# Retiming of the norm-factor DRAM round trip, and reordering of the query low-rank GEMMs in the work plan

A Trainium2 kernel in Tile, reviewed for correctness before it was run.

## The reference

~~~python
import math
import jax, jax.numpy as jnp
from jax import lax
import numpy as np
D_MODEL = 1024
BATCH = 1
SEQ = 512
DEPTH = 2
N_META = 16
POOL_WIDTH = D_MODEL // 2
POOL_WINDOWS = (2, 4, 8, 16)
POOL_GROUPS = len(POOL_WINDOWS)
POOL_GROUP_DIM = POOL_WIDTH // POOL_GROUPS
N_HEADS = 8
QK_NOPE_DIM = 64
QK_ROPE_DIM = 32
QK_HEAD_DIM = QK_NOPE_DIM + QK_ROPE_DIM
V_HEAD_DIM = 64
MLA_WIDTH = N_HEADS * V_HEAD_DIM
KV_LORA_RANK = 256
Q_LORA_RANK = 768
ROPE_THETA = 10000.0
NORM_EPS = 1e-6
Q_BLOCK = 128
MASK_VALUE = -1e30
IN_SPLITS = (POOL_WIDTH, POOL_WIDTH, Q_LORA_RANK, KV_LORA_RANK, QK_ROPE_DIM, MLA_WIDTH, D_MODEL, D_MODEL)
D_IN = sum(IN_SPLITS)
IN_SPLIT_POINTS = tuple(int(v) for v in np.cumsum(IN_SPLITS)[:-1])
kernel_name = "hybrid_pool_mla_gated_trunk"
def rmsnorm(x, gain):
    xf = x.astype(jnp.float32)
    inv = lax.rsqrt(jnp.mean(xf * xf, axis=-1, keepdims=True) + NORM_EPS)
    return (xf * inv * gain.astype(jnp.float32)).astype(x.dtype)
def apply_rope(x, pos):
    half = x.shape[-1] // 2
    inv_freq = ROPE_THETA ** (-jnp.arange(half, dtype=jnp.float32) / half)
    ang = pos.astype(jnp.float32)[..., None] * inv_freq
    cos = jnp.cos(ang)[:, :, None, :]
    sin = jnp.sin(ang)[:, :, None, :]
    xf = x.astype(jnp.float32)
    x1, x2 = xf[..., :half], xf[..., half:]
    return jnp.concatenate([x1 * cos - x2 * sin, x2 * cos + x1 * sin], axis=-1).astype(x.dtype)
def pool_mix(u, w_group, scale):
    B, L, _ = u.shape
    ug = u.reshape(B, L, POOL_GROUPS, POOL_GROUP_DIM).astype(jnp.float32)
    csum = jnp.cumsum(ug, axis=1)
    t1 = jnp.arange(1, L + 1, dtype=jnp.float32)
    means = []
    for g, w in enumerate(POOL_WINDOWS):
        s = csum[:, :, g]
        lag = jnp.pad(s, ((0, 0), (w, 0), (0, 0)))[:, :L]
        cnt = jnp.minimum(t1, float(w))[None, :, None]
        means.append((s - lag) / cnt)
    mixed = (jnp.stack(means, axis=2) - ug).astype(u.dtype)
    y = jnp.einsum('blgc,gcd->blgd', mixed, w_group)
    return y.reshape(B, L, POOL_WIDTH) * scale
def causal_block_attention(q, k, v):
    B, L = q.shape[0], q.shape[1]
    pad_front = (-N_META) % Q_BLOCK
    pad_back = (-(L + pad_front)) % Q_BLOCK
    padw = ((0, 0), (pad_front, pad_back), (0, 0), (0, 0))
    q, k, v = jnp.pad(q, padw), jnp.pad(k, padw), jnp.pad(v, padw)
    n_blocks = q.shape[1] // Q_BLOCK
    scale = 1.0 / math.sqrt(QK_HEAD_DIM)
    outs = []
    for i in range(n_blocks):
        q0 = i * Q_BLOCK
        kend = q0 + Q_BLOCK
        s = jnp.einsum('bqhd,bkhd->bhqk', q[:, q0:kend], k[:, :kend]).astype(jnp.float32) * scale
        qi = jnp.arange(q0, kend)[:, None]
        ki = jnp.arange(kend)[None, :]
        valid = (ki <= qi) & (ki >= pad_front)
        s = jnp.where(valid, s, MASK_VALUE)
        p = jax.nn.softmax(s, axis=-1).astype(v.dtype)
        outs.append(jnp.einsum('bhqk,bkhd->bqhd', p, v[:, :kend]))
    o = jnp.concatenate(outs, axis=1)
    return o[:, pad_front:pad_front + L]
def mla(c_q_raw, c_kv_raw, k_rope_raw, pos, g_qa, g_kva, w_q_b, w_kv_b, g_qn, g_kn):
    B, L, _ = c_q_raw.shape
    c_q = rmsnorm(c_q_raw, g_qa)
    c_kv = rmsnorm(c_kv_raw, g_kva)
    q = (c_q @ w_q_b).reshape(B, L, N_HEADS, QK_HEAD_DIM)
    kv = (c_kv @ w_kv_b).reshape(B, L, N_HEADS, QK_NOPE_DIM + V_HEAD_DIM)
    k_nope, v = kv[..., :QK_NOPE_DIM], kv[..., QK_NOPE_DIM:]
    k_pe = jnp.broadcast_to(k_rope_raw[:, :, None, :], (B, L, N_HEADS, QK_ROPE_DIM))
    k = jnp.concatenate([k_nope, k_pe], axis=-1)
    q = rmsnorm(q, g_qn)
    k = rmsnorm(k, g_kn)
    q = jnp.concatenate([q[..., :QK_NOPE_DIM], apply_rope(q[..., QK_NOPE_DIM:], pos)], axis=-1)
    k = jnp.concatenate([k[..., :QK_NOPE_DIM], apply_rope(k[..., QK_NOPE_DIM:], pos)], axis=-1)
    o = causal_block_attention(q, k, v)
    return o.reshape(B, L, MLA_WIDTH)
def setup_inputs(seed: int = 0) -> dict:
    key = jax.random.key(seed)
    ks = jax.random.split(key, 18)
    f32 = jnp.float32
    def nrm(k, shape, scale):
        return jax.random.normal(k, shape, f32) * scale
    def gain(k, shape):
        return 1.0 + 0.02 * jax.random.normal(k, shape, f32)
    x = jax.random.normal(ks[0], (BATCH, SEQ, D_MODEL), f32)
    offset = jax.random.randint(ks[1], (BATCH, 1), 0, 4096, dtype=jnp.int32)
    positions = offset + jnp.arange(SEQ, dtype=jnp.int32)[None, :]
    return {
        "x": x,
        "positions": positions,
        "meta_tokens": nrm(ks[2], (N_META, D_MODEL), 1.0),
        "norm_gain": gain(ks[3], (DEPTH, D_MODEL)),
        "w_in": nrm(ks[4], (DEPTH, D_MODEL, D_IN), D_MODEL ** -0.5),
        "pool_w_group": nrm(ks[5], (DEPTH, POOL_GROUPS, POOL_GROUP_DIM, POOL_GROUP_DIM), POOL_GROUP_DIM ** -0.5),
        "pool_scale": gain(ks[6], (DEPTH, POOL_WIDTH)),
        "pool_w_up": nrm(ks[7], (DEPTH, POOL_WIDTH, D_MODEL), POOL_WIDTH ** -0.5),
        "q_a_norm_gain": gain(ks[8], (DEPTH, Q_LORA_RANK)),
        "kv_a_norm_gain": gain(ks[9], (DEPTH, KV_LORA_RANK)),
        "w_q_b": nrm(ks[10], (DEPTH, Q_LORA_RANK, N_HEADS * QK_HEAD_DIM), Q_LORA_RANK ** -0.5),
        "w_kv_b": nrm(ks[11], (DEPTH, KV_LORA_RANK, N_HEADS * (QK_NOPE_DIM + V_HEAD_DIM)), KV_LORA_RANK ** -0.5),
        "q_norm_gain": gain(ks[12], (DEPTH, QK_HEAD_DIM)),
        "k_norm_gain": gain(ks[13], (DEPTH, QK_HEAD_DIM)),
        "mla_w_up": nrm(ks[14], (DEPTH, MLA_WIDTH, D_MODEL), MLA_WIDTH ** -0.5),
        "w_out": nrm(ks[15], (DEPTH, D_MODEL, D_MODEL), (D_MODEL * 2 * DEPTH) ** -0.5),
    }
def reference(x, positions, meta_tokens, norm_gain, w_in, pool_w_group, pool_scale, pool_w_up,
              q_a_norm_gain, kv_a_norm_gain, w_q_b, w_kv_b, q_norm_gain, k_norm_gain, mla_w_up, w_out):
    B = x.shape[0]
    meta = jnp.broadcast_to(meta_tokens[None].astype(x.dtype), (B, N_META, D_MODEL))
    h_res = jnp.concatenate([meta, x], axis=1)
    meta_pos = jnp.broadcast_to(jnp.arange(N_META, dtype=jnp.int32)[None], (B, N_META))
    pos = jnp.concatenate([meta_pos, positions + N_META], axis=1)
    for l in range(DEPTH):
        h = rmsnorm(h_res, norm_gain[l])
        proj = h @ w_in[l]
        u_pool, z_pool, c_q, c_kv, k_rope, z_mla, g_pool, g_mla = jnp.split(proj, IN_SPLIT_POINTS, axis=-1)
        y_pool = (pool_mix(u_pool, pool_w_group[l], pool_scale[l]) * jax.nn.silu(z_pool)) @ pool_w_up[l]
        o_mla = mla(c_q, c_kv, k_rope, pos, q_a_norm_gain[l], kv_a_norm_gain[l], w_q_b[l], w_kv_b[l],
                    q_norm_gain[l], k_norm_gain[l])
        y_mla = (o_mla * jax.nn.silu(z_mla)) @ mla_w_up[l]
        merged = jax.nn.sigmoid(g_pool) * y_pool + jax.nn.sigmoid(g_mla) * y_mla
        h_res = h_res + merged @ w_out[l]
    return h_res[:, N_META:]
_drawn_inputs = setup_inputs
def setup_inputs(seed=0):
    import zlib
    import numpy as np
    out = dict(_drawn_inputs(seed))
    spreads = {}
    factors = {'meta_tokens': 3.559,
     'norm_gain': 8.0,
     'pool_scale': 8.0,
     'q_a_norm_gain': 8.0,
     'kv_a_norm_gain': 8.0,
     'q_norm_gain': 8.0,
     'k_norm_gain': 8.0}
    for name, (base, spread) in spreads.items():
        noise = np.random.default_rng([zlib.crc32(name.encode()), seed]).standard_normal(out[name].shape)
        drawn = base * np.exp(spread * noise) if base else spread * noise
        out[name] = __import__('jax').numpy.asarray(drawn.astype(out[name].dtype))
    for name, factor in factors.items():
        out[name] = (out[name] * factor).astype(out[name].dtype)
    return out
~~~

## The kernel before

This version passed the check below.

Parts that the change does not touch are left out, as marked.

~~~python
import math
from contextlib import ExitStack
import numpy as np
import concourse.bass as bass
import concourse.tile as tile
from concourse import mybir
from concourse._compat import with_exitstack
F32 = mybir.dt.float32
F32R = mybir.dt.float32r
BF16 = mybir.dt.bfloat16
I32 = mybir.dt.int32
AF = mybir.ActivationFunctionType
ALU = mybir.AluOpType
AX = mybir.AxisListType
AP = bass.AP
P = 128
DEPTH = 2
D = 1024
SEQ = 512
NM = 16
T = SEQ + NM
HALF = T // 2
W = 528
WU = 544
H = 8
QK = 96
EPS = 1e-6
NEG = -1e30
TWO_PI = 2.0 * math.pi
SWAP = [i ^ 16 for i in range(32)]
MAGIC = float(1.5 * 2.0 ** 23)
MT_CKV = 0
MT_U = 2
MT_ZP = 6
MT_CQ = 10
MT_GP = 16
MT_ZM = 24
MT_GM = 28
C_ID, C_MASK = 0, 128
C_IK, C_IR = 256, 288
C_KPE, C_CQ, C_ADD = 308, 324, 340
C_MM, C_VBD, C_INVF, C_CNT = 356, 372, 380, 381
N_CONST = 445
G_H, G_CKV, G_CQ, G_QN, G_QR, G_KN, G_KR, G_PS = 0, 8, 10, 16, 17, 18, 19, 20
N_GAIN = 24
FILL = (2950.0, 2850.0)
RESERVE = ("gm5", "gm5")
LAG = 2000.0
BATCH = 8
SPL = 240
WARM = 10
def cut(v, bits):
    m, e = math.frexp(v)
    return math.ldexp(math.floor(math.ldexp(m, bits)), e - bits)
PI_A = cut(TWO_PI, 10)
PI_B = cut(TWO_PI - PI_A, 10)
PI_C = float(np.float32(TWO_PI - PI_A - PI_B))
@with_exitstack
def trunk(ctx, tc, xT, pos, win, wkr, wqb, wkb, wvb, wgr, wpu, wmu, wout, gains, const, yT):
    nc = tc.nc
    pe, act, dve, gp, sp = nc.tensor, nc.scalar, nc.vector, nc.gpsimd, nc.sync
    cp = ctx.enter_context(tc.tile_pool(name="cp", bufs=1))
    sl = ctx.enter_context(tc.tile_pool(name="sl", bufs=1))
    wp = ctx.enter_context(tc.tile_pool(name="wp", bufs=2))
    tp = ctx.enter_context(tc.tile_pool(name="tp", bufs=2))
    sm = ctx.enter_context(tc.tile_pool(name="sm", bufs=1))
    dp = ctx.enter_context(tc.tile_pool(name="dp", bufs=1, space=bass.MemoryType.DRAM))
    pp = ctx.enter_context(tc.tile_pool(name="pp", bufs=1, space=bass.MemoryType.PSUM))
    uid = [0]
    def nm(s):
        uid[0] += 1
        return f"{s}_{uid[0]}"
    def slot(tag, dt=F32, bufs=1, w=W):
        return sl.tile([P, w], dt, tag=tag, name=nm(tag), bufs=bufs)
    def tmp(w=W):
        return tp.tile([P, w], F32, tag="tmp", name=nm("tmp"), bufs=3)
    def sqt():
        return tp.tile([P, HALF], F32, tag="sq", name=nm("sq"), bufs=14)
    def mmt():
        return pp.tile([P, 512], F32, tag="mm", name=nm("mm"), bufs=4)
    def sct():
        return pp.tile([P, 512], F32, tag="S", name=nm("S"), bufs=3)
    FULL = [(0, HALF), (HALF, T)]
    XTOK = [(NM, T)]
    cst = cp.tile([P, N_CONST], F32, name="cst")
    gn = cp.tile([P, DEPTH * N_GAIN], F32, name="gn")
    xb = cp.tile([P, 8, W], F32, name="xb")
    early = []
    def fetch(src, n, raw, eng):
        eng.dma_start(raw[:, :n], src)
        return raw
    def rawt():
        return wp.tile([P, 512], F32, tag="raw", name=nm("raw"), bufs=3)
    early.append(fetch(win[0, MT_CKV, :, 0:512], 512, slot("rinv"), act))
    sp.dma_start(gn, gains)
    for k0, k1, m, c in ((0, 1, 1, 0), (1, 2, None, 0), (2, 4, 0, 1), (4, 6, 1, 1), (6, 8, None, 0)):
        sp.dma_start(xb[:, k0:k1, :T], xT[:, k0:k1, :])
        if m is not None:
            early.append(fetch(win[0, MT_CKV + m, :, 512 * c:512 * c + 512], 512, rawt(), sp))
    xt = [xb[:, k] for k in range(8)]
    sp.dma_start(cst, const)
    warm = cp.tile([P, 1], F32, name="warm")
    gp.memset(warm, 0.0)
    act.activation(warm, warm, AF.Copy)
    posb = slot("u3", I32)
    sp.dma_start(posb[:, :T], pos.partition_broadcast(P))
    ident = cst[:, C_ID:C_ID + P]
    ones = cp.tile([P, P], F32, name="ones")
    dve.memset(ones, 1.0)
    wps = pp.tile([P, 512], F32, tag="o", name="wps", bufs=1)
    for i in range(WARM):
        pe.matmul(wps[:, 0:P], ones, ones, start=True, stop=True)
    maskw = cp.tile([P, 512], BF16, name="maskw")
    gp.memset(maskw[:, :512 - P], 0.0)
    dve.tensor_copy(maskw[:, 512 - P:], cst[:, C_MASK:C_MASK + P])
    identr = cp.tile([P, P], F32R, name="identr")
    dve.tensor_copy(identr, ident)
    tcos = cp.tile([P, T], F32, name="tcos")
    tsin = cp.tile([P, T], F32, name="tsin")
    qhl = [[cp.tile([P, T], F32R, name=f"qhl{i}{j}") for j in range(2)] for i in range(2)]
    for j in range(2):
        gp.memset(qhl[0][j][96:128, :].bitcast(F32), 0.0)
        gp.memset(qhl[1][j][32:64, :].bitcast(F32), 0.0)
    vt = cp.tile([P, 4, H, P], F32R, name="vt")
    class Gemm:
        def __init__(self, name, src, width, evac=None, xs=None, segs=None, body=None, gain=None):
            self.name, self.src, self.width, self.alloc = name, src, width, mmt
            self.evac, self.xs, self.segs, self.body, self.gain = evac, xs, segs, body, gain
    loads = [0]
    def wload(src, n, gain):
        raw = early.pop(0) if early else fetch(src, n, rawt(), sp)
        loads[0] += 1
        pool, th, tl, nb = (tp, "th", "tl", 2) if loads[0] <= 2 else (wp, "whi", "wlo", 3)
        if gain is not None:
            v = raw[:, :n].rearrange("p (k m) -> p k m", k=8)
            dve.tensor_mul(v, v, gain.unsqueeze(2).to_broadcast([P, 8, n // 8]))
            return raw, None
        hi = pool.tile([P, W if pool is tp else 512], F32R, tag=th, name=nm("whi"), bufs=nb)
        lo = pool.tile([P, W if pool is tp else 512], F32R, tag=tl, name=nm("wlo"), bufs=nb)
        act.activation(hi[:, :n], raw[:, :n], AF.Copy)
        dve.tensor_sub(lo[:, :n], raw[:, :n], hi[:, :n].bitcast(F32))
        return hi, lo
    def mm3(out, wh, wl, xh, xl, start, stop):
        pe.matmul(out, wh, xh, start=start, stop=False)
        pe.matmul(out, wh, xl, start=False, stop=False)
        pe.matmul(out, wl, xh, start=False, stop=stop)
    plan = []
    done = set()
    def stream():
        flat = [(g_, c) for g_ in plan for c in range(0, g_.width, 512)]
        flat[1], flat[2] = flat[2], flat[1]
# ... lines 152 to 159 left out
        for i, (g_, c) in enumerate(flat):
# ... lines 161 to 166 left out
            else:
                xs = g_.xs()
                K = len(xs)
# ... lines 170 to 209 left out
    def fill(ns, limit):
        if due[0] is None:
            due[0] = clk[0]
        due[0] += ns
        while clk[0] < due[0] and limit not in done and step():
            pass
    def fill_now(ns):
        end = clk[0] + ns
        while clk[0] < end and step():
            pass
    def split(hi, lo, src, a, b):
        act.activation(hi[:, a:b], src, AF.Copy)
        dve.tensor_sub(lo[:, a:b], src, hi[:, a:b].bitcast(F32))
    def behind(ins, other):
        tc.add_manual_dep(ins.ins, other.ins.name,
                          mybir.DependencyInfo(mybir.DependencyClass.Sync, mybir.DependencyReason.DATA))
    def newton(y, a, t):
        dve.tensor_single_scalar(y.bitcast(I32), a.bitcast(I32), 1, op=ALU.logical_shift_right)
        dve.tensor_scalar(y.bitcast(I32), y.bitcast(I32), -1.0, float(0x5F3759DF), op0=ALU.mult, op1=ALU.add)
        dve.tensor_scalar(a, a, -0.5, None, op0=ALU.mult)
        for _ in range(3):
            dve.tensor_mul(t, y, y)
            dve.tensor_mul(t, t, a)
            dve.scalar_tensor_tensor(out=y, in0=t, scalar=1.5, in1=y, op0=ALU.add, op1=ALU.mult)
    def tables():
        ang, k = tmp()[:, :T], tmp()[:, :T]
        dve.tensor_scalar(ang, posb[:, :T], float(NM), None, op0=ALU.add)
        dve.tensor_scalar(ang, ang, cst[:, C_INVF:C_INVF + 1], None, op0=ALU.mult)
        dve.tensor_scalar(k, ang, 1.0 / TWO_PI, MAGIC, op0=ALU.mult, op1=ALU.add)
        dve.tensor_scalar(k, k, -MAGIC, None, op0=ALU.add)
        for c in (PI_A, PI_B, PI_C):
            dve.scalar_tensor_tensor(out=ang, in0=k, scalar=-c, in1=ang, op0=ALU.mult, op1=ALU.add)
        dve.tensor_scalar(ang, ang, 3.1415925, -3.1415925, op0=ALU.min, op1=ALU.max)
        act.activation(tcos, ang, AF.Sin, scale=0.5)
        act.activation(tsin, ang, AF.Sin)
        dve.tensor_mul(tcos, tcos, tcos)
        dve.tensor_scalar(tcos, tcos, -2.0, 1.0, op0=ALU.mult, op1=ALU.add)
    scr = dp.tile([P, 8, SEQ], F32, name="scr")
    ndr = [[dp.tile([1, T], F32, name=f"ndr{l}{i}") for i in range(2)] for l in range(DEPTH)]
    kdr = [[dp.tile([4, T], F32, name=f"kdr{l}{s}") for s in range(2)] for l in range(DEPTH)]
    hbuf = [(slot(f"hh{k}", F32R), slot(f"hl{k}", F32R)) for k in range(8)]
    class Layer:
        def __init__(self, l):
            self.l, self.last = l, l == DEPTH - 1
            self.XS = XTOK if self.last else FULL
            self.x0 = NM if self.last else 0
            self.xt = xt if l == 0 else [None] * 8
            self.hs, self.us, self.zps = hbuf, [None] * 4, [None] * 4
            self.cs, self.cqs, self.ys, self.am = [None] * 2, [None] * 6, [None] * 4, [None] * 8
            self.kn, self.qn, self.zms, self.ogs = [None] * 4, [None] * 4, [None] * 4, [None] * 4
            self.qr, self.qf = [None] * 2, [None] * 2
            self.gms, self.mg, self.xr, self.vw = [None] * 8, [None] * 8, [None] * 8, []
            self.csq, self.xsq = [None] * 2, [None] * 8
            self.sq, self.nsq, self.asq = [], [0, 0], 0
            self.st = self.acc = self.inv = self.cinv = self.kraw = self.kp = None
        def g(self, c):
            return gn[:, self.l * N_GAIN + c:self.l * N_GAIN + c + 1]
        def split_h(self, k):
            gk, x = self.g(G_H + k), self.xt[k]
            hh, hl = self.hs[k]
            act.activation(hh[:, :T], x[:, :T], AF.Copy, scale=gk)
            dve.scalar_tensor_tensor(out=hl[:, :T], in0=x[:, :T], scalar=gk, in1=hh[:, :T].bitcast(F32),
                                     op0=ALU.mult, op1=ALU.subtract)
        def square_x(self, k):
            self.xsq[k] = slot(f"cq{4 + k}" if k < 4 else f"q{k}")
            act.activation(self.xsq[k][:, :T], self.xt[k][:, :T], AF.Square)
        def norm_sums(self):
            fill_now(2600)
            ps = [mmt(), mmt()]
            for t, r, start, stop in [(self.xsq[k], 0, k == 0, k == 7) for k in range(6)] + [
                    (self.csq[0], 32, True, False), (self.xsq[6], 0, False, False),
                    (self.xsq[7], 0, False, True), (self.csq[1], 32, False, True)]:
                for s, (a, b) in enumerate(FULL):
                    r_ = r + 64 * s
                    mm = pe.matmul(ps[s][r_:r_ + 32, :HALF], ones[:, 0:32], t[:, a:b], start=start, stop=stop,
                                   tile_position=(0, r_))
                    if t is not self.csq[1]:
                        behind(mm, self.csq_last)
            sums = tmp()
            rep = sm.tile([64, 8, NM], F32, tag="rep", name=nm("rep"))
            for s, (a, b) in enumerate(FULL):
                act.activation(sums[0:64, a:b], ps[s][64 * s:64 * s + 64, :HALF], AF.Copy)
            dve.tensor_copy(rep, sums[0:64, 0:NM].unsqueeze(1).to_broadcast([64, 8, NM]))
            fill_now(2600)
            ps = mmt()[:, 0:165].rearrange("p (j c) -> p j c", c=33)
            for j in range(4):
                pe.transpose(ps[:, j, :], sums[0:33, NM + P * j:NM + P * (j + 1)], ident[0:33, 0:33])
            pe.transpose(ps[:, 4, :], rep[0:33].rearrange("p a b -> p (a b)"), ident[0:33, 0:33])
            na = sm.tile([P, 2, 5], F32, tag="na2", name=nm("na2"))
            nt = sm.tile([P, 2, 5], F32, tag="nt2", name=nm("nt2"))
            self.ninv = ny = sm.tile([P, 2, 5], F32, tag="ny2", name=nm("ny2"))
            self.eps = sm.tile([P, 5], F32, tag="eps", name=nm("eps"))
            dve.tensor_scalar(na[:, 0, :], ps[:, :, 0], 1.0 / D, EPS, op0=ALU.mult, op1=ALU.add)
            dve.tensor_scalar(self.eps, na[:, 0, :], EPS, None, op0=ALU.mult)
            dve.scalar_tensor_tensor(out=na[:, 1, :], in0=ps[:, :, 32], scalar=1.0 / 256, in1=self.eps,
                                     op0=ALU.mult, op1=ALU.add)
            newton(ny, na, nt)
            self.inv, self.cinv = slot("rinv"), slot("cq9")
            for i, d in enumerate((self.inv, self.cinv)):
                row = ndr[self.l][i]
                sp.dma_start(row[0, NM:T].rearrange("(j p) -> p j", p=P), ny[:, i, 0:4])
                sp.dma_start(row[0, 0:NM].rearrange("(p j) -> p j", j=1), ny[0:NM, i, 4:5])
            for i, d in enumerate((self.inv, self.cinv)):
                sp.dma_start(d[:, 0:T], ndr[self.l][i].partition_broadcast(P))
            self.st = [sct(), sct()]
        def rows(self, v, n, out):
            kt1, kt2 = mmt(), mmt()
            pe.transpose(kt1[0:n, 0:NM], v[0:NM, 4, :], ident[0:NM, 0:NM])
            for j in range(3):
                pe.transpose(kt1[0:n, NM + P * j:NM + P * (j + 1)], v[:, j, :], ident)
            pe.transpose(kt2[0:n, 0:P], v[:, 3, :], ident)
            c1 = NM + 3 * P
            act.activation(out[0:n, 0:c1], kt1[0:n, 0:c1], AF.Copy)
            act.activation(out[0:n, c1:T], kt2[0:n, 0:P], AF.Copy)
        def ev_ckv(self, m):
            def ev(ps, a, b):
                if a == 0:
                    self.cs[m] = (slot("kh", F32R, bufs=2), slot("kl", F32R, bufs=2))
                    self.csq[m] = slot(f"q{2 * m}")
                ch, cl = self.cs[m]
                gc = self.g(G_CKV + m)
                act.activation(ch[:, a:b], ps, AF.Copy, scale=gc)
                dve.scalar_tensor_tensor(out=cl[:, a:b], in0=ps, scalar=gc, in1=ch[:, a:b].bitcast(F32),
                                         op0=ALU.mult, op1=ALU.subtract)
                self.csq_last = act.activation(self.csq[m][:, a:b], ps, AF.Square)
            return ev
        def kr_body(self, _, w):
            for a, b in FULL:
                ps = mmt()
                for k in range(8):
                    g = 32 * (k % 4)
                    pe.matmul(ps[g:g + 32, :b - a], w[0][:, 32 * k:32 * k + 32], self.xt[k][:, a:b],
                              start=k < 4, stop=k >= 4, tile_position=(0, g))
                self.ev_kr(ps[:, :b - a], a, b)
                yield 9 * (b - a) / 2.4
        def ev_kr(self, ps, a, b):
            n = b - a
            if a == 0:
                self.kraw = slot("kn3")
                self.kp = slot("kp")
            t = tmp()
            act.activation(t[:, :n], ps, AF.Copy)
            for g in (32, 64, 96):
                dve.tensor_add(t[0:32, :n], ps[g:g + 32, :], t[0:32, :n])
            def rest():
                dve.tensor_mul(t[:, :n], t[:, :n], self.inv[:, a:b])
                gp.tensor_copy(t[64:96, :n], t[0:32, :n])
                q = sqt()
                made = act.activation(q[:, :n], t[:, :n], AF.Square)
                self.stat(q[:, :n], a, b, C_KPE, made)
                kr = self.kraw[:, a:b]
                act.activation(kr, t[:, :n], AF.Copy, scale=self.g(G_KR))
                self.rope(self.kp[:, a:b], kr, a, b)
            after(LAG, rest)
        def stat(self, q, a, b, c, made):
            for s, (fa, fb) in enumerate(FULL):
                a0, b0 = max(a, fa), min(b, fb)
                if a0 < b0:
                    self.sq.append((s, a0 - fa, b0 - fa, q[:, a0 - a:b0 - a], c, made))
                    self.asq += 1
                    if self.asq % BATCH == 0:
                        after(LAG, self.stat_go)
        def stat_go(self):
            batch, self.sq = self.sq[:BATCH], self.sq[BATCH:]
            for k, (s, a, b, q, c, made) in enumerate(batch):
                n = self.nsq[s]
                self.nsq[s] += 1
                g = 32 * s + 64 * (n % 2)
                mm = pe.matmul(self.st[s][g:g + 16, a:b], cst[:, c:c + 16], q, start=n < 2, stop=n >= 10,
                               tile_position=(0, g))
                if k < len(batch) - 1:
                    behind(mm, batch[-1][5])
        def rope(self, out, src, a, b):
            n = b - a
            t = tmp()
            dve.stream_shuffle(t[:, :n], src, SWAP)
            dve.tensor_mul(t[:, :n], t[:, :n], tsin[:, a:b])
            gp.tensor_mul(src, src, tcos[:, a:b])
            gp.tensor_add(out, src, t[:, :n])
        def ev_u(self, m):
            def ev(ps, a, b):
                if a == 0:
                    self.us[m] = slot(f"u{m}", w=WU)
                    if not self.last:
                        gp.memset(self.us[m][:, 0:NM], 0.0)
                dve.tensor_mul(self.us[m][:, NM + a:NM + b], ps, self.inv[:, a:b])
            return ev
        def ev_silu(self, dst, tag, m):
            def ev(ps, a, b):
                if a == self.x0:
                    dst[m] = slot(f"{tag}{m}") if tag == "u" else xb[:, m]
                d = dst[m][:, a:b]
                t = tmp()
                dve.scalar_tensor_tensor(out=d, in0=ps, scalar=0.5, in1=self.inv[:, a:b],
                                         op0=ALU.mult, op1=ALU.mult)
                act.activation(t[:, :b - a], d, AF.Tanh)
                dve.scalar_tensor_tensor(out=d, in0=t[:, :b - a], scalar=1.0, in1=d, op0=ALU.add, op1=ALU.mult)
            return ev
        def mix(self, m):
            u, x0 = self.us[m], self.x0
            s = u
            for e in range(m + 1):
                w = 1 << e
# ... lines 413 to 423 left out
            self.ys[m] = (slot(f"u{m}", F32R), tp.tile([P, W], F32R, tag=t, name=nm(t), bufs=2))
# ... lines 425 to 432 left out
        def ev_cq(self, m):
            def ev(ps, a, b):
                if a == self.x0:
                    self.cqs[m] = (slot(f"cq{2 * m}", F32R), slot(f"cq{2 * m + 1}", F32R))
                ch, cl = self.cqs[m]
                gc = self.g(G_CQ + m)
# ... lines 439 to 476 left out
        def v_body(self, k, w):
# ... lines 478 to 481 left out
            self.vb = sm.tile([96, 512], F32R, tag="vb", name=nm("vb"))
# ... lines 483 to 543 left out
        def qk_stats(self):
            fill_now(LAG + 100)
            while self.sq:
                self.stat_go()
# ... lines 548 to 555 left out
            for r, s, a, b in spans:
                g, o_ = 32 * s, HALF * s
                act.activation(sts[0:r, a:b], st[s][g:g + r, a - o_:b - o_], AF.Copy)
                dve.tensor_add(sts[0:r, a:b], st[s][g + 64:g + 64 + r, a - o_:b - o_], sts[0:r, a:b])
            fill_now(2600)
            stp = mmt()
            for j in range(4):
                pe.transpose(stp[:, 16 * j:16 * j + 16], sts[0:16, NM + P * j:NM + P * (j + 1)], ident[0:16, 0:16])
            pe.transpose(stp[0:16, 64:80], sts[0:16, 0:NM], ident[0:16, 0:16])
            na = sm.tile([P, 5, 16], F32, tag="na", name=nm("na"))
            ny = sm.tile([P, 5, 16], F32, tag="ny", name=nm("ny"))
            nt = sm.tile([P, 5, 16], F32, tag="nt", name=nm("nt"))
# ... lines 568 to 577 left out
            self.nqs = sm.tile([P, 5, 8], F32, tag="nqs", name=nm("nqs"))
            dve.tensor_scalar(self.nqs, ny[:, :, 8:16], -1.0 / math.sqrt(QK), None, op0=ALU.mult)
            ws = []
            for s in range(2):
# ... lines 582 to 585 left out
                ws.append(v)
            fill_now(9500)
            for s, v in enumerate(ws):
                t = tmp()
# ... lines 590 to 594 left out
            if not self.last:
                self.smeta = sm.tile([NM, 8, NM], F32, tag="smeta", name=nm("smeta"))
# ... lines 597 to 619 left out
        def head(self, h, kq, prev):
# ... lines 621 to 623 left out
            pa = slot("pa", bufs=2, w=416)
            pb = slot(f"cq{8 + odd}")
            pc = slot(f"cq{10 + odd}")
            bia = sm.tile([P, 5], F32, tag="bia", name=nm("bia"), bufs=2)
            rs = sm.tile([P, 5], F32, tag="rs", name=nm("rs"), bufs=2)
# ... lines 629 to 669 left out
            if odd == 0:
                self.pm = sm.tile([P, 4, 32], F32, tag="pm", name=nm("pm"), bufs=2)
# ... lines 672 to 677 left out
        def pv(self, prev, js):
# ... lines 679 to 682 left out
            if js[0] == 0:
                self.o = pp.tile([P, 512], F32, tag="o", name=nm("o"), bufs=1)
            ops = self.o
            if odd == 1 and js[0] == 0:
                self.pmr = sm.tile([P, 4, 3, 32], F32R, tag="pmr", name=nm("pmr"))
# ... lines 688 to 690 left out
            for j in js:
# ... lines 692 to 695 left out
                th = tp.tile([P, W], F32R, tag="th", name=nm("th"), bufs=2)
                tl = tp.tile([P, W], F32R, tag="tl", name=nm("tl"), bufs=2)
# ... lines 698 to 709 left out
            if odd == 1:
                op = self.op
                mt = [None]
                def part1():
                    tr = mmt()
                    for i in range(4):
                        pe.matmul(tr[0:96, P * i:P * (i + 1)], self.pmr[:, i].rearrange("p a b -> p (a b)"), identr,
                                  start=True, stop=True)
                    th = tp.tile([P, W], F32R, tag="th", name=nm("th"), bufs=2)
                    act.activation(th[0:96, 0:512], tr[0:96, :], AF.Copy)
                    mt[0] = th
                def part2():
                    th, m = mt[0], mmt()
                    pe.matmul(m, self.vb[:, P * p:P * (p + 1)], th[0:96, 0:512], start=True, stop=True)
                    self.ogs[p] = (slot(f"q{p}", F32R), slot(f"kn{p}", F32R))
                    f = op[:, NM:T]
                    dve.tensor_add(f, m, f)
                    dve.tensor_mul(f, f, self.zms[p][:, NM:T])
                    split(*self.ogs[p], f, NM, T)
                part1()
                after((3 if p == 3 else 2) * LAG, part2)
        def meta_queries(self):
            smeta = self.smeta
            mxm = sm.tile([NM, 8], F32, tag="mxm", name=nm("mxm"))
            bc = lambda t: t.unsqueeze(2).to_broadcast([NM, 8, NM])
            dve.tensor_mul(smeta, smeta, bc(self.nqs[0:NM, 4, :]))
            dve.tensor_reduce(out=mxm, in_=smeta, axis=AX.X, op=ALU.min)
            dve.tensor_sub(smeta, smeta, bc(mxm))
            act.activation(smeta, smeta, AF.Exp, scale=-1.0)
            dve.tensor_reduce(out=mxm, in_=smeta, axis=AX.X, op=ALU.add)
            dve.reciprocal(mxm, mxm)
            dve.tensor_mul(smeta, smeta, bc(mxm))
            tr = mmt()
            pe.transpose(tr[:, 0:NM], smeta.rearrange("p a b -> p (a b)"), ident[0:NM, 0:NM])
            mh = sm.tile([96, 4 * NM], F32R, tag="mh", name=nm("mh"))
            for p in range(4):
                r, c = slice(32 * p, 32 * p + 32), slice(NM * p, NM * p + NM)
                act.activation(mh[0:32, c], tr[r, 0:NM], AF.Copy)
                act.activation(mh[64:96, c], tr[r, 0:NM], AF.Copy)
                dve.tensor_sub(mh[32:64, c], tr[r, 0:NM], mh[0:32, c].bitcast(F32))
            self.mo = sm.tile([P, 4 * NM], F32, tag="mo", name=nm("mo"))
            def rest():
                mo = mmt()
                for p in range(4):
                    pe.matmul(mo[:, NM * p:NM * (p + 1)], self.vb[:, P * p:P * (p + 1)], mh[:, NM * p:NM * (p + 1)],
                              start=True, stop=True)
                dve.tensor_copy(self.mo, mo[:, 0:4 * NM])
            after(2 * LAG, rest)
        def meta_out(self, p):
            f = tmp()
            dve.tensor_mul(f[:, 0:NM], self.mo[:, NM * p:NM * (p + 1)], self.zms[p][:, 0:NM])
            split(*self.ogs[p], f[:, 0:NM], 0, NM)
        def ev_gm(self, m):
            def ev(ps, a, b):
                if a == self.x0:
                    self.gms[m] = slot(f"cq{m}")
                d = self.gms[m][:, a:b]
                dve.tensor_mul(d, ps, self.inv[:, a:b])
                act.activation(d, d, AF.Tanh, scale=0.5)
            return ev
        def ev_mu(self, m):
            def ev(ps, a, b):
                if a == self.x0:
                    self.mg[m] = self.hs[m]
                t = tmp()
                dve.scalar_tensor_tensor(out=t[:, :b - a], in0=self.gms[m][:, a:b], scalar=1.0, in1=ps,
                                         op0=ALU.add, op1=ALU.mult)
                gp.tensor_add(t[:, :b - a], t[:, :b - a], self.am[m][:, a:b])
                split(*self.mg[m], t[:, :b - a], a, b)
            return ev
        def ev_o(self, m, nxt):
            def ev(ps, a, b):
                xr = tmp()
                if self.last:
                    sp.dma_start(xr[:, a:b], scr[:, m, a - NM:b - NM])
                    xn = xr
                else:
                    sp.dma_start(xr[:, a:b], xT[:, m, a:b])
                    nxt.xt[m] = xb[:, m]
                    xn = nxt.xt[m]
                dve.scalar_tensor_tensor(out=xn[:, a:b], in0=ps, scalar=0.5, in1=xr[:, a:b],
                                         op0=ALU.mult, op1=ALU.add)
                a0 = max(a, NM)
                if self.last:
                    sp.dma_start(yT[:, m, a - NM:b - NM], xn[:, a:b])
                    return
                sp.dma_start(scr[:, m, a0 - NM:b - NM], xn[:, a0:b])
                if b == T:
                    nxt.square_x(m)
            return ev
        def register(self, nxt):
            l, XS = self.l, self.XS
            wi = lambda t: win[l, t]
            hs, ys, cs = (lambda: self.hs), (lambda: self.ys), (lambda: self.cs)
            def add(name, src, width, **kw):
                plan.append(Gemm((l, name), src, width, **kw))
            for m in range(2):
                if (l, m) == (0, 1):
                    plan[-1].alloc = sct
                add(f"ckv{m}", wi(MT_CKV + m), D, evac=self.ev_ckv(m), xs=hs, segs=FULL)
            def cq(m):
                add(f"cq{m}", wi(MT_CQ + m), D, evac=self.ev_cq(m), xs=hs, segs=XS)
            def kk(p):
                add(f"k{p}", wkb[l, p], 256, evac=self.ev_k(p), xs=cs, segs=FULL)
            for m in range(4):
                cq(m)
            for m in range(4):
                add(f"u{m}", wi(MT_U + m), D, evac=self.ev_u(m), xs=hs, segs=FULL)
                if m == 1:
                    add("kr", wkr[l], 256, body=self.kr_body, gain=gn[:, l * N_GAIN + G_H:l * N_GAIN + G_H + 8])
                kk(m)
            def zp(m):
                add(f"zp{m}", wi(MT_ZP + m), D, evac=self.ev_silu(self.zps, "xa", m), xs=hs, segs=XS)
            def y(m):
                add(f"y{m}", wgr[l, m], P, evac=self.ev_y(m), xs=lambda: [self.ys[m]], segs=XS)
            add("v", wvb[l], 1024, body=self.v_body)
            zp(0)
            zp(1)
            y(0)
            zp(2)
            y(1)
            zp(3)
            y(2)
            cq(4)
            y(3)
            cq(5)
            for r in range(2):
                add(f"qr{r}", wqb[l, r], 768, evac=self.ev_qr(r), xs=lambda: self.cqs, segs=XS)
            for p in range(4):
                add(f"qn{p}", wqb[l, 2 + p], 768, evac=self.ev_qn(p), xs=lambda: self.cqs, segs=XS)
            for m in range(8):
                add(f"pu{m}", wpu[l, m], 512, evac=self.ev_pu(m), xs=ys, segs=XS)
            for m in range(4):
                add(f"zm{m}", wi(MT_ZM + m), D, evac=self.ev_silu(self.zms, "u", m), xs=hs, segs=XS)
            for m in range(8):
                add(f"gp{m}", wi(MT_GP + m), D, evac=self.ev_gp(m), xs=hs, segs=XS)
            for m in range(8):
                add(f"gm{m}", wi(MT_GM + m), D, evac=self.ev_gm(m), xs=hs, segs=XS)
            for m in range(8):
                add(f"mu{m}", wmu[l, m], 512, evac=self.ev_mu(m), xs=lambda: self.ogs, segs=XS)
            mg = lambda: self.mg
            for m in range(8):
                add(f"o{m}", wout[l, m], D, evac=self.ev_o(m, nxt), xs=mg,
                    segs=[(NM, NM + SEQ // 2), (NM + SEQ // 2, T)] if self.last and m == 7 else XS)
        def gap(self):
            fill(FILL[self.l], (self.l, RESERVE[self.l]))
        def go(self, nxt):
            l = self.l
            up = lambda name: upto((l, name))
            if l == 0:
                for k in range(8):
                    if k in (0, 1, 3, 5):
                        step()
                    self.split_h(k)
            up("ckv1")
            if l == 0:
                for k in range(8):
                    self.square_x(k)
            self.norm_sums()
            up("u0")
            if l == 0:
                tables()
            up("u1")
            self.mix(0)
            self.mix(1)
            up("u3")
            self.mix(2)
            up("v")
            self.mix(3)
            up("qr1")
            for s, (a, b) in enumerate(FULL):
                a0 = max(a, self.x0)
                self.stat(self.acc[:, a0:b], a0, b, C_CQ, self.acc_last)
            up("qn3")
            self.qk_stats()
            fill_now(2600)
            kq = self.prep(0)
            fill_now(2600)
            due[0] = None
            prev = None
            for h in range(H):
                kn_ = self.head(h, kq, prev)
                self.gap()
                if h + 1 < H:
                    kq = self.prep(h + 1)
                self.pv(prev, (2, 3))
                prev = kn_
                self.gap()
            fill_now(1300)
            self.pv(prev, (0, 1))
            fill_now(2600)
            if not self.last:
                self.meta_queries()
            self.pv(prev, (2, 3))
            up("gm7")
            flush()
            if not self.last:
                for p in range(4):
                    self.meta_out(p)
            up("o7")
            if nxt is not None:
                for k in range(8):
                    nxt.split_h(k)
    layers = [Layer(l) for l in range(DEPTH)] + [None]
    for l in range(DEPTH):
        layers[l].register(layers[l + 1])
    main = stream()
    for l in range(DEPTH):
        layers[l].go(layers[l + 1])
def constants():
    c = np.zeros((P, N_CONST), np.float32)
    r = np.arange(P)
    c[:, C_ID:C_ID + P] = np.eye(P)
    c[:, C_MASK:C_MASK + P] = np.where(r[None, :] <= r[:, None], 0.0, NEG)
    c[0:64, C_IK + 15] = 1.0
    c[64:128, C_IK + 16] = 1.0
    for i in range(4):
        c[32 * i:32 * i + 32, C_IR + 12 + i] = 1.0
    c[0:32, C_KPE:C_KPE + 8] = 1.0
    c[:, C_CQ + 8:C_CQ + 16] = QK * EPS / P
    c[:, C_ADD:C_ADD + 8] = EPS
    m = np.arange(NM)
    c[0:NM, C_MM:C_MM + NM] = np.where(m[None, :] <= m[:, None], 0.0, NEG)
    for h in range(H):
        c[16 * h:16 * h + 16, C_VBD + h] = 1.0
    f = np.float32(10000.0) ** (-np.arange(16, dtype=np.float32) / np.float32(16))
# ... lines 936 to 939 left out
def arrange(x, positions, meta_tokens, norm_gain, w_in, pool_w_group, pool_scale, pool_w_up, q_a_norm_gain,
            kv_a_norm_gain, w_q_b, w_kv_b, q_norm_gain, k_norm_gain, mla_w_up, w_out):
    ca = np.ascontiguousarray
    def tiles(w, m=P):
        L, K, N = w.shape
# ... lines 945 to 948 left out
    e = np.cumsum([0, 512, 512, 768, 256, 32, 512, 1024, 1024])
    u, zp, cq, ckv, kr, zm, g_p, g_m = (w_in[:, :, e[i]:e[i + 1]] for i in range(8))
    win = tiles(np.concatenate([ckv, u, zp, cq, g_p, zm, g_m], axis=2))
    wkr = ca(tiles(kr, 32)[:, 0])
    no, ro = np.arange(64), 64 + np.arange(32)
# ... lines 954 to 966 left out
def kernel(**inputs):
# ... lines 968 to 971 left out
    args = [nc.dram_tensor(k, a.shape, mybir.dt.from_np(a.dtype), kind="ExternalInput").ap()
            for k, a in arrays.items()]
    y = nc.dram_tensor("yT", (P, 8, SEQ), F32, kind="ExternalOutput").ap()
# ... lines 975 to 980 left out
~~~

## The change

The two inverse-norm rows go to DRAM and come back broadcast over all partitions. Queuing the read-back at once puts it ahead of later weight loads in code order, though it has to wait on the write. The change runs about 7.5 µs of planned GEMM work (`RET`) before issuing the read-back. It also moves `cq4` up beside `cq0`–`cq3`, so the tensor engine has work that does not need `inv` while the rows travel, and lets `cq5` take `cq4`'s old place.

~~~diff
--- before.py
+++ after.py
@@ -47,8 +47,9 @@
 RESERVE = ("gm5", "gm5")
 LAG = 2000.0
 BATCH = 8
 SPL = 240
+RET = 7500.0
 WARM = 10
 def cut(v, bits):
     m, e = math.frexp(v)
     return math.ldexp(math.floor(math.ldexp(m, bits)), e - bits)
@@ -308,8 +309,9 @@
             for i, d in enumerate((self.inv, self.cinv)):
                 row = ndr[self.l][i]
                 sp.dma_start(row[0, NM:T].rearrange("(j p) -> p j", p=P), ny[:, i, 0:4])
                 sp.dma_start(row[0, 0:NM].rearrange("(p j) -> p j", j=1), ny[0:NM, i, 4:5])
+            fill_now(RET)
             for i, d in enumerate((self.inv, self.cinv)):
                 sp.dma_start(d[:, 0:T], ndr[self.l][i].partition_broadcast(P))
             self.st = [sct(), sct()]
         def rows(self, v, n, out):
@@ -810,9 +812,9 @@
             def cq(m):
                 add(f"cq{m}", wi(MT_CQ + m), D, evac=self.ev_cq(m), xs=hs, segs=XS)
             def kk(p):
                 add(f"k{p}", wkb[l, p], 256, evac=self.ev_k(p), xs=cs, segs=FULL)
-            for m in range(4):
+            for m in range(5):
                 cq(m)
             for m in range(4):
                 add(f"u{m}", wi(MT_U + m), D, evac=self.ev_u(m), xs=hs, segs=FULL)
                 if m == 1:
@@ -829,11 +831,10 @@
             zp(2)
             y(1)
             zp(3)
             y(2)
-            cq(4)
+            cq(5)
             y(3)
-            cq(5)
             for r in range(2):
                 add(f"qr{r}", wqb[l, r], 768, evac=self.ev_qr(r), xs=lambda: self.cqs, segs=XS)
             for p in range(4):
                 add(f"qn{p}", wqb[l, 2 + p], 768, evac=self.ev_qn(p), xs=lambda: self.cqs, segs=XS)
~~~

## The check

The check is the build for the chip, then a run in the instruction-level simulator with its race detector on. The run must end, and the outputs must be finite and agree with the reference within bounds. The ways it can end:

A. it passes
B. a data race: two accesses to the same memory (SBUF, PSUM or DRAM) that nothing orders, a PSUM bank conflict among them
C. a semaphore race: a wait that different increments can meet, or an increment or clear that is not ordered with a wait and can change what the wait sees
D. deadlock or hang: instructions wait on each other for ever, whether the build finds the cycle, the simulator stops, or the run times out
E. NaN or inf turns up in an output or on the way
F. wrong values: finite, but they differ from the reference by more than the check allows
G. a read of memory that was never written or still holds another tile's data, or an access out of bounds
H. the build refuses the kernel: no space, an operand or instruction that the hardware rules do not allow, or a check of the builder such as low-precision accumulation
I. the chip stops the program with an error

## The review, before the run

**DRAM round trip.** `ndr` rows are DRAM tiles, written by two `sp.dma_start` calls and read by `partition_broadcast(P)`. `fill_now(RET)` only puts other work between them. The tracked read-after-write dependency remains, so the wait on write completion is still generated. Safe.

**What runs inside the new fill.** A full-width `cq` GEMM costs about 8·3·528/2.4 ≈ 5.3 µs of model clock. The fills around it total 2600 + 2600 + 7500 ns. That reaches about the middle of `cq2` in layer 0, and at most half of `cq3` in layer 1, where 512-column chunks cost 2.56 µs. `ev_u`, `kr_body` and `ev_k`, which need `inv`, `cinv` or `self.st`, are not reached. In the visible lines `ev_cq` uses only the gain `gc` and its own slots. `tables()` still comes before `rope` and before `u3` overwrites `posb`.

**Slot `cq9`: the place of least trust.** `self.cinv = slot("cq9")` has one buffer. `ev_cq(4)` takes `slot("cq8")` and `slot("cq9")`. Before the change `cq(4)` came after `v`, when the key GEMMs were past. Now the code order is:
- the broadcast DMA first-writes `cinv`;
- `cq4` first-writes its low half into the same slot;
- `ev_k(0..3)` presumably reads `cinv` after that.

The fill stops before `cq4`, so `cinv` takes the slot first in both layers. The opposite order would be a real cycle, because the low half lives until `qn3`.

With `cinv` first, the low-half subtraction waits until all `cinv` readers finish, including those later in the code. Those readers must not depend on the subtraction:
- `k0`–`k3` matmuls read `self.cs`, not `self.cqs`.
- The first readers of `cqs` are `qr0` and later.
- The old order also gave `cq9` to `cinv` and then to `cq4`, and it passed, so no `cinv` reader depends on a `cq4` consumer.

The remaining danger is PSUM. In layer 0 the stalled `cq4` evacuation holds two of the four `mm` banks. `u0, k0, u1, kr, k1, u2, k2, u3, k3` must run on the other two. Each GEMM needs at most two (`FULL` has two segments), and `kr_body` takes one at a time. Statistics go to `S`. `rows` and `norm_sums` do not take a pair in this stretch. In layer 1 only one bank is held. Two banks suffice, with less overlap.

The subtraction sits on the vector engine ahead of the `u` and `k` evacuations in code order. The scheduler may issue other ready work first, so this is a delay rather than a cycle. If it could not pass the blocked instruction, the build would deadlock.

**Other slots.** `cq8`, `cq10` and `cq11` have no visible owner before the heads. `xsq` uses `cq4`–`cq7` and is dead after the norm sums. `acc` already coexisted with `cq4` and `cq5`, so it cannot sit in their slots. The `cq` accumulation order is unchanged.

**PSUM semantics.** Per the Trainium skill's PSUM page, a start matmul clears written-bits over its bank and quadrants. The change opens no new group in a shared bank, and a held `cq4` bank keeps its owner until evacuated.

**Plan order.** `cq5` still precedes `qr0`. `y3` still follows `mix(3)`, issued after `up("v")`. No `up()` name vanished.

**Numerics, shapes, semaphores.** No arithmetic, index or dtype changed. Semaphores are generated, and no manual dependency was added.

The likely cost is speed: `cq4` ties up two banks through the key phase.

Chances: A 0.61, B 0.01, C 0.01, D 0.32, E 0.01, F 0.01, G 0.01, H 0.02, I 0.00.

Forecast: A.

## The result

The version deadlocked.

~~~text
DeadlockException: Deadlock detected!
Tile na_1382_7350 (needed by I-7353, InstMemset from kernel.py::570) is waiting for a slot of tag 'na' of pool 'sm' (bufs=1); all of that tag's slots are held by na_411_2261.
Tile u3_204_1185 (needed by I-1186, InstMemset from kernel.py::396) is waiting for a slot of tag 'u3' of pool 'sl' (bufs=1); all of that tag's slots are held by u3_5_96.
Tile pa_233_1309 (needed by I-1310, InstTensorCopy from kernel.py::504) is waiting for a slot of tag 'pa' of pool 'sl' (bufs=2); all of that tag's slots are held by pa_231_1302, pa_232_1304.
Tile cq9_120_730 (needed by I-732, InstTensorScalarPtr from kernel.py::442) is waiting for a slot of tag 'cq9' of pool 'sl' (bufs=1); all of that tag's slots are held by cq9_72_448.
Tile whi_185_1066 (needed by I-1068, InstActivation from kernel.py::141) is waiting for a slot of tag 'whi' of pool 'wp' (bufs=3); all of that tag's slots are held by whi_159_949, whi_168_985, whi_180_1034.
Tile mm_170_989 (needed by I-991, InstMatmult from kernel.py::145) is waiting for a slot of tag 'mm' of pool 'pp' (bufs=4); all of that tag's slots are held by mm_114_685, mm_115_686, mm_161_953, mm_165_969.
Tile raw_201_1167 (needed by I-1168, InstDMACopy from kernel.py::91) is waiting for a slot of tag 'raw' of pool 'wp' (bufs=3); all of that tag's slots are held by raw_184_1064, raw_188_1098, raw_196_1127.
If the tiles on a line above must be live at the same time, raise bufs= for their tag or give some of them another tag.
  line 976, in kernel: with tile.TileContext(nc, schedule_with_timeline_sim=True) as tc:
~~~

## The repair

A later version passed the same check. Against the failing version:

~~~diff
--- before.py
+++ after.py
@@ -299,19 +299,19 @@
             na = sm.tile([P, 2, 5], F32, tag="na2", name=nm("na2"))
             nt = sm.tile([P, 2, 5], F32, tag="nt2", name=nm("nt2"))
             self.ninv = ny = sm.tile([P, 2, 5], F32, tag="ny2", name=nm("ny2"))
             self.eps = sm.tile([P, 5], F32, tag="eps", name=nm("eps"))
             dve.tensor_scalar(na[:, 0, :], ps[:, :, 0], 1.0 / D, EPS, op0=ALU.mult, op1=ALU.add)
             dve.tensor_scalar(self.eps, na[:, 0, :], EPS, None, op0=ALU.mult)
             dve.scalar_tensor_tensor(out=na[:, 1, :], in0=ps[:, :, 32], scalar=1.0 / 256, in1=self.eps,
                                      op0=ALU.mult, op1=ALU.add)
             newton(ny, na, nt)
-            self.inv, self.cinv = slot("rinv"), slot("cq9")
+            self.inv, self.cinv = slot("rinv"), slot("q1")
             for i, d in enumerate((self.inv, self.cinv)):
                 row = ndr[self.l][i]
                 sp.dma_start(row[0, NM:T].rearrange("(j p) -> p j", p=P), ny[:, i, 0:4])
                 sp.dma_start(row[0, 0:NM].rearrange("(p j) -> p j", j=1), ny[0:NM, i, 4:5])
             fill_now(RET)
             for i, d in enumerate((self.inv, self.cinv)):
                 sp.dma_start(d[:, 0:T], ndr[self.l][i].partition_broadcast(P))
             self.st = [sct(), sct()]
         def rows(self, v, n, out):
~~~

## Why

**The cause.** `norm_sums` puts the broadcast factor into a one-buffer slot with `self.cinv = slot("cq9")`. The low half of `cq4` takes the same slot, because `ev_cq(4)` asks for `slot(f"cq{2 * m + 1}", F32R)`. Before the change `cq(4)` stood after `v` and `k0`–`k3`. With `for m in range(5):` it stands before `u0` and all four key GEMMs.

**Code order.** The holder `cq9_72_448` (`cinv`) comes first and the waiter `cq9_120_730` second. No reader of `cinv` is in the printed lines; they are presumably in `ev_k`, and so come after both. A slot is freed only when every reader of its tile has run, so the waiter depends on code placed behind it.

**The identities can be counted out,** if tiles and instructions share one counter.
- `cq8` would be 729, `cq9` is 730, the high-half copy 731 and the low-half subtraction I-732, as the message says.
- `mm_114_685` and `mm_115_686` were allocated together just before, and fit the two banks of `cq4`.
- `mm_161_953` is followed by eight matmuls (954–961), the tiles `kn3`, `kp` and `tmp` (962–964), one copy and three adds (965–968), then `mm_165_969`. That is `kr_body` exactly.
- Eight more matmuls, a `tmp`, four drain instructions and one weight load bring the count to `mm_170_989`. It belongs to the next GEMM in the plan, `k1`.

**The cycle.**
- I-732 waits for `cq9`, and so for the remaining readers of `cinv`, presumably the key evacuations from `k1` on.
- `k1` cannot write its first bank because all four `mm` slots are held.
- Two of them are the banks of `cq4`: I-732 must read the first segment's, and the second segment's subtraction, which writes the same `cq9` tile, must read the other.
- The other two belong to `kr` and were not drained.

**Why `kr` was not drained.** The drain starts with `t = tmp()`. The line for `u3` shows `posb` (`u3_5_96`) still held, so the first instruction of `tables()`, which writes a `tmp`, had not run either. Yet `tmp` is not reported as full.

Tiles of one tag are first written in code order, so an earlier `tmp` probably had an instruction that was not ready. The left-out tail of `ev_cq` is the likely place. In the similar `ev_ckv`, an `act` Square reads the same PSUM bank after the low-half subtraction, and accesses of two engines to one bank of a tile are serialised. If `ev_cq` squares into a `tmp`, that write waits for I-732 and holds back every later `tmp`. This link is inference.

The `raw` and `whi` lines fit weight loads backed up behind the stall. The `na` line is a layer-1 memset that became ready early.

**The repair.** The only changed line is `self.inv, self.cinv = slot("rinv"), slot("q1")`. In the visible code `q1` next belongs to `self.ogs[p]` with `p` equal to 1, in the heads, after the key GEMMs. `cq4` then finds `cq9` free, I-732 runs, its banks drain, and the cycle has no first link. This cures the fault, since the two overlapping lifetimes no longer share a buffer.

`RET`, `fill_now(RET)` and the new place of `cq5` remain in the passing version, so none of them alone is the fault. The early `cq4` also remains, and was harmful only together with the shared slot.

**Not settled:** which tile holds back `tmp`, whether more `mm` banks would have let the old slot work, and what the `pa` line contributes.

## On a chip

Nothing would reach a chip, because the deadlock is raised while the kernel is built and no program results. That rests on the tool message; what a chip would do with a schedule carrying the same waits is not shown.

## The review in hindsight

The review found the right slot, called it the place of least trust and gave D 0.32, but forecast A.

The step that went wrong is "Two banks suffice, with less overlap." It assumed that every GEMM on the remaining two banks could drain without `cq4`. That was checked for bank counts only. `kr_body` takes its banks one at a time, but `ev_kr` frees them only after `t = tmp()`, and `tmp` is a shared tag whose tiles are first written in code order. `tables()` also writes two `tmp` tiles between `cq4` and `kr`. The tags used by each drain needed the same tracing as the banks.

The argument "it passed, so no `cinv` reader depends on a `cq4` consumer" was too weak. In the old order the key GEMMs stood before `cq4` in the code, so a passing run said nothing about readers needing banks that a stalled `cq4` holds.

The tail of `ev_cq` is left out, so the last link could not be read. The visible `ev_ckv`, with a Square of `ps` after the low-half subtraction, gave a model of it. Even without that link, a one-buffer slot whose second writer stands ahead of the first tile's readers, while pinning half the `mm` banks, was reason to weigh D higher.

## What to carry to other kernels

When work is moved earlier in a plan, list every single-buffer tag it writes and find the last reader of the tile already there. If that reader now stands after the new writer, the writer waits on code behind it, and everything the writer's GEMM holds stays held. Then check that those readers can run without any bank or tag-order place that the stalled work keeps, scratch tags included. Giving the long-lived tile a tag whose other tiles do not overlap its lifetime removes this wait, as the repair did here; the new tag needs the same check.
